# A change to a kernel

A Trainium2 kernel in raw Bass. Each change is traced through the code before it is run; then its result is given, and at the end why.

## The inputs

From the reference program:

~~~python
D_MODEL = 1024
BATCH = 1
SEQ = 256
DEPTH = 2
GROUP_WIDTH = D_MODEL // 2
D_MIX = 3 * GROUP_WIDTH
ATTN_HEADS = 4
ATTN_HEAD_DIM = GROUP_WIDTH // (2 * ATTN_HEADS)
Q_BLOCK = 128
SSD_HEAD_DIM = 64
SSD_HEADS = GROUP_WIDTH // SSD_HEAD_DIM
SSD_GROUPS = 2
SSD_STATE = 128
SSD_CONV = 4
SSD_CHUNK = 128
SSD_XBC = GROUP_WIDTH + 2 * SSD_GROUPS * SSD_STATE
SC_WIDTH = GROUP_WIDTH
SC_CONV = 3
D_FF = 2816
N_EXPERTS = 8
TOP_K = 2
D_FF_EXPERT = 3584
MOE_BLOCK = 256
EPS = 1e-6
QK_WIDTH = ATTN_HEADS * 2 * ATTN_HEAD_DIM
IN_WIDTHS = (QK_WIDTH, QK_WIDTH, ATTN_HEADS * 2 * ATTN_HEAD_DIM,
             GROUP_WIDTH, SSD_XBC, SSD_HEADS,
             SC_WIDTH, SC_WIDTH, SC_WIDTH)
IN_COLS = sum(IN_WIDTHS)
IN_SPLITS = tuple(int(v) for v in np.cumsum(IN_WIDTHS)[:-1])
kernel_name = 'hymba_style_diffattn_ssd_shortconv_moe'
~~~

The reference program's inputs, by name, type and shape:

~~~text
x: float32 [1, 256, 1024]
c: float32 [1, 1024]
w_mod: float32 [2, 1024, 6144]
b_mod: float32 [2, 6144]
norm_mix_pre: float32 [2, 1024]
norm_mix_post: float32 [2, 1024]
norm_ffn_pre: float32 [2, 1024]
norm_ffn_post: float32 [2, 1024]
w_in: float32 [2, 1024, 4616]
w_out: float32 [2, 1536, 1024]
lambda_qk: float32 [2, 4, 64]
attn_subln: float32 [2, 128]
ssd_conv_w: float32 [2, 4, 1024]
ssd_conv_b: float32 [2, 1024]
ssd_dt_bias: float32 [2, 8]
ssd_a_log: float32 [2, 8]
ssd_d: float32 [2, 8]
ssd_norm: float32 [2, 512]
sconv_w: float32 [2, 3, 512]
ffn_w1: float32 [1, 1024, 2816]
ffn_w3: float32 [1, 1024, 2816]
ffn_w2: float32 [1, 2816, 1024]
moe_router: float32 [1, 1024, 8]
moe_w1: float32 [1, 8, 1024, 3584]
moe_w3: float32 [1, 8, 1024, 3584]
moe_w2: float32 [1, 8, 3584, 1024]
~~~

## The kernel

This version passes the check below. Parts that the changes do not touch are left out, as marked.

~~~python
import math
from contextlib import ExitStack
import concourse.bass as bass
from concourse import mybir
ALU = mybir.AluOpType
ACT = mybir.ActivationFunctionType
AX = mybir.AxisListType
F32 = mybir.dt.float32
F32R = mybir.dt.float32r
I32 = mybir.dt.int32
U32 = mybir.dt.uint32
P = 128
# ... lines 13 to 16 left out
DEPTH = 2
# ... lines 18 to 26 left out
KT = D // P
# ... lines 28 to 55 left out
PARTS = 4
NMOD = 6 * PARTS
FIRST_MOD = 2 * PARTS
# ... lines 59 to 72 left out
    7: [("pt", 0), ("sc", 1), ("decay", 0)],
    8: [("pv", 0), ("pt", 1), ("sc", 2)],
    9: [("pv", 1), ("pt", 2), ("sc", 3), ("ssd", 0)],
    10: [("pv", 2), ("pt", 3), ("sc", 4), ("decay", 1)],
    11: [("pv", 3), ("pt", 4), ("sc", 5)],
    12: [("pv", 4), ("pt", 5), ("sc", 6), ("ssd", 1)],
    13: [("pv", 5), ("pt", 6), ("sc", 7)],
    14: [("pv", 6), ("pt", 7)],
    15: [("pv", 7)],
    17: [("attT", 0)],
}
BEHIND = {
    0: [("dt_sp", 0), ("conv", 0)], 1: [("conv_out", 0), ("conv", 1)], 2: [("conv_out", 1), ("cum_sub", 0), ("conv", 2)],
    3: [("conv_out", 2), ("conv", 3)], 4: [("conv_out", 3), ("tile", 0)],
    5: [("tok_out", 0)],
    6: [("exp", 0), ("pd", 0), ("tile", 1)],
    7: [("pt_out", 0), ("exp", 1), ("dec_exp", 0), ("pd", 1), ("dec_cb", 0), ("tile", 2)],
    8: [("pt_out", 1), ("pv_out", 0), ("exp", 2), ("pd", 2), ("tile", 3)],
    9: [("pt_out", 2), ("pv_out", 1), ("exp", 3), ("pd", 3), ("y", 0), ("tile", 4)],
    10: [("pt_out", 3), ("pv_out", 2), ("exp", 4), ("dec_exp", 1), ("pd", 4), ("dec_cb", 1), ("tile", 5)],
    11: [("pt_out", 4), ("pv_out", 3), ("exp", 5), ("pd", 5), ("tile", 6)],
    12: [("pt_out", 5), ("pv_out", 4), ("exp", 6), ("pd", 6), ("y", 1), ("tile", 7)],
    13: [("pt_out", 6), ("pv_out", 5), ("exp", 7), ("pd", 7), ("sconv", 0)],
    14: [("pt_out", 7), ("pv_out", 6), ("sconv_split", 0)],
    15: [("pv_out", 7), ("att_ss", 0), ("sconv", 1)],
    16: [("attnorm", 0), ("sconv_split", 1)],
    17: [("zy", 0), ("attmix", 0), ("ssdnorm", 0)],
}
WITHIN = {0: [("ssdn", 0), ("tile", 8)], 1: [("tile", 9)], 2: [("ssdT", 0), ("tile", 10)], 3: [("tile", 11)]}
# ... lines 102 to 113 stand in the diff
        small += [("S", "w1", c, 0), ("S", "w1", c, 1), ("S", "w3", c, 0), ("S", "w3", c, 1)]
        if c:
            small += [("S", "w2", c - 1, 0), ("S", "w2", c - 1, 1)]
    small += [("S", "w2", NSMALL * NCH - 1, 0), ("S", "w2", NSMALL * NCH - 1, 1)]
    slots = []
    for ch in range(NCH):
        behind = [4, 4 if ch == 0 else 5, 6, 6, 5, 4] if ch < NCH - 1 else [7, 7, 7, 7, 3, 0]
        for (kind, half), n in zip([("w1", 0), ("w1", 1), ("w3", 0), ("w3", 1), ("w2", 0), ("w2", 1)], behind):
            slots.append(("B", kind, ch, half))
            slots += small[:n]
            del small[:n]
    assert not small and len(slots) == G_SLOTS
    return slots
GROUP = group()
AT = {slot: g for g, slot in enumerate(GROUP)}
LAST_C = NSMALL * NCH - 1
def steps_at(*steps):
    table = {}
    for g, step in steps:
        table.setdefault(min(g, G_SLOTS - 1), []).append(step)
    return table
def s_at(c):
    return max(AT["S", "w3", c, 1], AT["S", "w2", c - 1, 1] if c else 0)
def b_at(ch):
    return AT["B", "w3", ch, 1] + 3
def sum_at(j):
    return AT["S", "w2", NCH * j + NCH - 1, 1]
def lag(c):
# ... lines 142 to 167 left out
def dve_rows(l, i):
    return [k for k in range(KT // PARTS) if k not in pe_rows(l, i)]
def starts(l, i):
    return not any(dve_rows(l, m) for m in range(i - i % PARTS, i))
def schedule():
    s = []
    staged = [DEPTH * (NOUT + len(WOUT_ORDER)) + 3 * NQ]
    def split(l=0):
        if staged[0]:
            staged[0] -= 1
            s.append(("split", l, 0))
    def sums(l, v):
        s.extend([("modcol", l, 2 * v), ("modcol", l, 2 * v + 1)])
    def mods(l, a, b):
        for i in range(a, b):
            if pe_rows(l, i):
                s.append(("pemod", l, i))
            if dve_rows(l, i):
                s.append(("mod", l, i))
    mods(0, 0, PARTS)
    s.append(("xn", 0, 0))
    s.append(("params", 0, 0))
    sums(0, 0)
    mods(0, PARTS, FIRST_MOD - 1)
    s.append(("pebias", 0, 0))
    mods(0, FIRST_MOD - 1, FIRST_MOD)
    s.append(("xnT", 0, 0))
    sums(0, 1)
    split()
    s.append(("modfin", 0, 0))
    for l in range(DEPTH):
        if l:
# ... lines 200 to 205 stand in the diff
                s.append(("mod",) + tiles[j] if name == "tile" else (name, l, j))
        for i in range(NOUT):
            if i == 0:
                for _ in range(1 if l else LEAD - 1):
                    split()
            s.append(("out", l, i))
            steps(BESIDE.get(i, []))
            split(l)
            if l == 0 and i == 0:
                s.append(("lam", 0, 0))
            s.extend(("modcol", l, 2 * v + half) for v, half in SUM_AT[l].get(i, []))
            steps(BEHIND.get(i, []))
            if i == max(SUM_AT[l]):
                s.append(("modfin", l, 1))
            if l and i == 14:
                steps([("tile", 8)])
# ... lines 222 to 241 stand in the diff
            whole = [tiles[m][0:1] + (tiles[m][1] // PARTS,) for m in range(PARTS - 1, len(tiles), PARTS)]
            made = summed = 0
            for q in range(NQ + 1):
                for step in (("up", q), ("gate", q), ("down", q - 1)):
                    if step[1] not in range(NQ):
                        continue
                    if step == ("down", NQ - 1):
                        s.append(("grow", l, 1))
                        s.append(("modfin", 1, 0))
                    s.append((step[0], l, step[1]))
# ... lines 252 to 258 stand in the diff
                        if summed == 2:
                            s.append(("modfin", 0, 3))
# ... lines 261 to 267 stand in the diff
WIDE = ["pre_mix", "post_mix", "pre_ffn", "post_ffn"]
RMS_OF = dict(pre_mix=D, ssd=GW // SG, attn=2 * HD, post_mix=D, pre_ffn=D, post_ffn=D)
def lam_init(layer):
    return 0.8 - 0.6 * math.exp(-0.3 * layer)
def build(nc, x, c, w_mod, b_mod, norm_mix_pre, norm_mix_post, norm_ffn_pre, norm_ffn_post,
          w_in, w_out, lambda_qk, attn_subln, ssd_conv_w, ssd_conv_b, ssd_dt_bias,
          ssd_a_log, ssd_d, ssd_norm, sconv_w, ffn_w1, ffn_w3, ffn_w2,
          moe_router, moe_w1, moe_w3, moe_w2, out):
    def k_rows(w, k0, nk, col, n):
        return w.rearrange("(t p) n -> p t n", p=P)[:, k0:k0 + nk, col:col + n]
    def out_slot(l, i):
        kind, half = OUTS[i]
        if kind in TOKEN_MAJOR:
            return k_rows(w_in[l], half * 4, 4, OFF[kind], 512)
        return k_rows(w_in[l], 0, KT, OFF[kind] + 256 * half, 256)
    def mod_tile(l, i):
        return k_rows(w_mod[l], KT // PARTS * (i % PARTS), KT // PARTS, D * (i // PARTS), D)
    SCHED = schedule()
    of_step = {"out": out_slot,
               "wout": lambda l, n: k_rows(w_out[l], 2 * WOUT_ORDER[n], 2, 0, D),
               "up": lambda l, q: k_rows(ffn_w1[0], 0, KT, q * 256, 256),
               "gate": lambda l, q: k_rows(ffn_w3[0], 0, KT, q * 256, 256),
               "down": lambda l, q: k_rows(ffn_w2[0], 2 * q, 2, 0, D)}
    staged_src = [of_step[name](l, i) for name, l, i in SCHED if name in of_step]
    ND = len(staged_src)
    staged_at = {step: k for k, step in enumerate(one for one in SCHED if one[0] in of_step)}
    stream = []
    stream_of, stream_of_mod, stream_of_pe = [], [], []
    for name, l, i in SCHED:
        if name in ("mod", "pemod"):
            if name == "pemod" or not pe_rows(l, i):
                stream.append([mod_tile(l, i), None, None])
            (stream_of_pe if name == "pemod" else stream_of_mod).append(len(stream) - 1)
            stream[-1][1 if name == "mod" else 2] = len(stream_of_pe if name == "pemod" else stream_of_mod)
        elif name == "split":
            stream.append([staged_src[len(stream_of)], None, None])
            stream_of.append(len(stream) - 1)
    NS = len(stream)
    used_by = {n: k + 1 for k, n in enumerate(stream_of)}
    assert len(stream_of) == ND and all(n in used_by for n in range(NS - RING, NS))
# ... lines 308 to 313 left out
    assert len(JOB) == JOB_SLOTS and JOB_SLOTS % MRING == 0 and G_SLOTS % MRING == 0 and JOB_SLOTS % JSTAGES == 0
# ... lines 315 to 324 left out
    with ExitStack() as ctx:
# ... lines 326 to 353 left out
        gcol = sb("gcol", [P, DEPTH, 2, KT])
# ... lines 355 to 357 left out
        ident = sb("ident", [P, P])
# ... lines 359 to 463 left out
        epick = m("epick", [P, NCOL, NE])
        larger = epick[:, 0:NE, :]
        ejobf = m("ejobf", [P, NCOL - 1])
        fold = m("fold", [P, SMALL])
        sx = m("sx", [P, KT, 2 * SMALL], F32R)
        def big(a):
            return a.rearrange("p (k n) -> p k n", k=4)[:, :, 0:BIG]
        m_big, a_big_hi, a_big_lo = big(m_act[:].rearrange("p t n -> p (t n)")), *[
            big(a[:].rearrange("p t k n -> p (t k n)")) for a in (a_hi, a_lo)]
        s_up, s_gate = gate_row[0:SMALL, :].rearrange("p (two n) -> p two n", two=2), gate_rows[0:SMALL, :, :]
        s_silu, s_act = m_silu[:, 0:FCH // 2], m_silu[:, FCH // 2:]
        s_sum, s_raw = y_back[:, 1, 0, :], y_back[:, 1, 1, :]
        b_sum = xn
        gsel = y_back[:, 1].rearrange("p t d -> p (t d)")[:, 0:(2 + NSMALL) * TT * P].rearrange(
            "p (j t n) -> p j t n", j=2 + NSMALL, t=TT)
        G_BIG2, G_BIG1, G_SMALL = 0, 1, 2
        njf = m("njf", [P, 1])
        FIRST_ROWS = (G_SMALL, G_BIG2, G_BIG1)
        LATER_ROWS = tuple(range(G_SMALL + 1, G_SMALL + NSMALL))
        ROWS_OF = FIRST_ROWS + LATER_ROWS
        def rows_n(j):
            return P if j < G_SMALL else SMALL
        def x_rows(j):
            n = ROWS_OF.index(j) % 3
            return (xg[:] if n == 0 else h_tok[:, n - 1, :])[0:rows_n(j)]
        h_rows = nc.dram_tensor("tokens", (SEQ, D), F32, kind="Internal").ap()
        y_rows = nc.dram_tensor("moe_rows", ((NCOL + 1) * P, D), F32, kind="Internal").ap()
        ps = ctx.enter_context(nc.psum_tensor("ps", [P, 8, 512], F32))
# ... lines 492 to 500 stand in the diff
        def whole_vector(n):
            l, v = n // 6, n % 6
            return 1 + max(k for k, (ll, i) in enumerate(mod_tiles) if (ll, i // PARTS) == (l, v))
        FIN_AT = {fin: n + 1 for n, fin in enumerate((l, i) for name, l, i in SCHED if name == "modfin")}
        PEB = 1
        SSDB = 3
        DTC, ACC, ALC, CBC = 0, 16, 32, 256
# ... lines 508 to 514 stand in the diff
        SUP, SGATE = 6, 7
        def ahead(job):
            return 0 if isinstance(job, int) else job * JOB_SLOTS + G_SLOTS
        def ahead_landed(job):
            return 0 if isinstance(job, int) else job * (16 * JOB_SLOTS // MRING) + 16 * G_SLOTS // MRING
        def moe_raw(i):
            p = i % MRING
            return ring[:, (NS + p) % RING, :] if p < RING else extra_raw[:]
        def moe_lo(i):
            p = i % MRING
            return ring_lo[:, (NS + p) % RING, :] if p < RING else extra_lo[:]
        def moe_landed(i):
            p = i % MRING
            n = (NS + p) % RING
            return (landed[n], 16 * (len(range(n, NS, RING)) + i // MRING + 1)) if p < RING else (
                extra_landed, 16 * (i // MRING + 1))
        PART = SLOT // 2
        def big_of(bank, f):
            return ps[:, bank + f, :].rearrange("p (k n) -> p k n", k=2)[:, :, 0:BIG]
        def small_cols(bank):
            return ps[:, bank, 0:FCH // 2]
        def parts_of(i, job=0):
            here = 0 if isinstance(job, int) else job * (2 * JOB_SLOTS) + 2 * G_SLOTS
            return [here + (ND + 2 * i + part + 1) for part in range(2)]
        def columns(part):
            return slice(part * PART, (part + 1) * PART)
        GD = ND + JOB_SLOTS
        landed = [sem(f"weights_landed{i}") for i in range(RING)]
        extra_landed = sem("extra_landed")
# ... lines 544 to 547 left out
        macc_ready = sem("macc_ready")
        mcol_done = sem("mcol_done")
# ... lines 550 to 562 left out
        mod_ready = sem("mod_ready")
        grow_done = sem("grow_done")
        grow_ready = sem("grow_ready")
# ... lines 566 to 720 left out
        def _(pool):
# ... lines 722 to 725 left out
            nc.gpsimd.memset(ident[:], 0.0)
            nc.gpsimd.drain()
            nc.gpsimd.affine_select(out=ident[:], in_=ident[:], compare_op=ALU.not_equal, fill=1.0,
# ... lines 729 to 760 left out
            assert len(cleared) == CLEARED
# ... lines 762 to 847 left out
        def _(act):
# ... lines 849 to 872 left out
            nc.scalar.copy(ident_r[:], ident[:])
# ... lines 874 to 900 left out
            for name, l, i in SCHED:
# ... lines 902 to 922 left out
                elif name == "norm":
                    n = 2 * l + i
                    act.wait_ge(mod_ready, FIN_AT[(l, 0) if i == 0 else LAST_FIN[l]])
# ... lines 926 to 959 left out
                elif name == "dec_exp":
                    act.wait_ge(row_done, 2 * l + i + 1)
                    for h in range(SH):
                        last = nc.scalar.activation(decay[:, h, :], pair(4)[:, h * P:(h + 1) * P], ACT.Exp,
# ... lines 964 to 1005 left out
                elif name == "ssdT":
                    act.wait_ge(ssdT, l + 1)
                    for j in range(4):
                        last = nc.scalar.activation(h_hi[:, 4 + j, :], pair(4)[:, j * SEQ:(j + 1) * SEQ], ACT.Identity,
# ... lines 1010 to 1012 left out
                elif name == "grow":
# ... lines 1014 to 1016 left out
                    nc.scalar.copy((gate_row if i == 0 else gate_last if l else gate_ffn)[:],
                                   pair(grow_bank(l, i))).then_inc(grow_ready, 1)
                elif name == "post":
                    if (l, i) == (0, 1):
                        act.wait_ge(rows_cleared, 16 * CLEARED)
                    for t in range(TT):
# ... lines 1023 to 1026 left out
                        square_block(l, ("post_mix", "post_ffn")[i], t, pair(4 * i + 2 * t))
# ... lines 1028 to 1068 left out
            def expert(job, first):
# ... lines 1070 to 1083 left out
                if not first:
                    act.wait_ge(st_used, ahead(job) + (ND + 1))
                    act.wait_ge(y_free, job + 1)
                    nc.scalar.copy(y_e[:], pair(YB)).then_inc(ye_out, 1)
# ... lines 1088 to 1111 left out
            for g in range(G_SLOTS):
# ... lines 1113 to 1117 left out
                for step, c in GROUP_ACT.get(g, ()):
                    if step == "y0":
                        act.wait_ge(st_used, GD)
                        act.wait_ge(y_free, 1)
                        nc.scalar.copy(y_e[:], pair(YB)).then_inc(ye_out, 1)
# ... lines 1123 to 1148 left out
                    elif step == "raw":
# ... lines 1150 to 1152 left out
                        nc.scalar.copy(s_raw, pair(YB)).then_inc(sraw_ready, 1)
                    elif step == "sum":
# ... lines 1155 to 1157 left out
                        nc.scalar.copy(s_sum[0:SMALL, :], pair(YB)[0:SMALL, :]).then_inc(ssum_out, 1)
# ... lines 1159 to 1183 left out
        def _(dve):
            nc.vector.memset(praw[:], 0.0).then_inc(zeroed, 1)
            def per_head(a):
                return a.unsqueeze(2).to_broadcast([P, SH, SP_])
# ... lines 1188 to 1223 left out
            def post_norm(l, s):
                name = ("post_mix", "post_ffn")[s]
                dve.wait_ge(grow_ready, 2 * l + s + 1)
                for t in range(TT):
                    dve.wait_ge(xs_ready, block_of(l, name, t))
                    gated(t, pair(4 * s + 2 * t), gate_ffn if s else gate_row)
# ... lines 1230 to 1232 left out
            for name, l, i in SCHED:
# ... lines 1234 to 1241 left out
                elif name == "mod":
                    n = stream_of_mod[n_macc]
                    vector = 6 * l + i // PARTS
                    dve.wait_ge(landed[n % RING], 16 * (n // RING + 1))
                    if i % PARTS == 0 and vector >= 2:
                        dve.wait_ge(mcol_done, 2 * (vector - 1))
                    w = ring[:, n % RING, :].rearrange("p (k n) -> p k n", k=KT // PARTS)
                    acc = macc[vector % 2][:]
                    for k in dve_rows(l, i):
                        kt = KT // PARTS * (i % PARTS) + k
# ... lines 1252 to 1259 left out
                elif name == "modfin":
                    first, end = FINS[l, i]
# ... lines 1262 to 1264 left out
                    nc.vector.tensor_tensor(modc[:, l, a:b], ps[:, mod_bank(l, first), a:b], bias, ALU.add)
                    nc.vector.drain()
                    for s, (pre, post) in enumerate((("pre_mix", "post_mix"), ("pre_ffn", "post_ffn"))):
# ... lines 1268 to 1271 left out
                        if a <= o + 2 * KT < b:
                            nc.vector.tensor_tensor(gcol[:, l, s], modc[:, l, o + 2 * KT:o + 3 * KT],
                                                    cols(1, GAIN[post] + KT * l, KT), ALU.mult)
                    nc.vector.drain().then_inc(mod_ready, 1)
# ... lines 1276 to 1317 left out
                elif name == "dt_sp":
                    dve.wait_ge(dt_mm, l + 1)
                    bias = small[:, DT_BIAS, SH * l:SH * (l + 1)].unsqueeze(1).to_broadcast([P, TT, SH])
# ... lines 1321 to 1346 left out
                    an = aexp[:, SH * l:SH * (l + 1)].unsqueeze(1).to_broadcast([P, TT, SH])
# ... lines 1348 to 1366 left out
                elif name == "dec_cb":
                    dve.wait_ge(dec_ready, 2 * l + i + 1)
                    for g in range(SG):
                        cb = ps[:, SSDB, CBC + g * P:CBC + (g + 1) * P].unsqueeze(1).to_broadcast([P, 4, P])
# ... lines 1371 to 1386 left out
                elif name == "ssdn":
                    r = rq(l, "ssd")
                    dve.wait_ge(rstd_ready, 2 * l + 2)
                    for t in range(TT):
                        rs = rstd[:, r, t * SG:(t + 1) * SG].unsqueeze(2).to_broadcast([P, SG, 256])
# ... lines 1392 to 1416 left out
                elif name == "sc":
# ... lines 1418 to 1424 left out
                    mk = maskq[:].rearrange("p a n -> p (a n)")[:, SEQ - n:SEQ].unsqueeze(1).to_broadcast([P, 2, n])
# ... lines 1426 to 1445 left out
                elif name == "attnorm":
                    r = rq(l, "attn")
                    dve.wait_ge(rstd_ready, 2 * l + 1)
                    for t in range(TT):
                        rs = rstd[:, r, t * HEADS:(t + 1) * HEADS].unsqueeze(2).to_broadcast([P, HEADS, P])
# ... lines 1451 to 1461 left out
                elif name == "ssdT":
                    for j in range(4):
                        if j % 2 == 0:
                            dve.wait_ge(mixh_ready, 6 * l + 5 + j // 2)
                        last = nc.vector.scalar_tensor_tensor(out=h_lo[:, 4 + j, :], in0=pair(4)[:, j * SEQ:(j + 1) * SEQ],
# ... lines 1467 to 1536 left out
            nc.vector.tensor_tensor(fold[:], ident[:, 0:SMALL], ident[:, SMALL:], ALU.add)
# ... lines 1538 to 1543 left out
            def ranks():
# ... lines 1545 to 1549 left out
                nc.vector.tensor_tensor(larger[:], key[:].unsqueeze(1).to_broadcast([P, NE, NE]),
                                        key[:].unsqueeze(2).to_broadcast([P, NE, NE]), ALU.is_gt)
# ... lines 1552 to 1567 left out
            def more_jobs():
# ... lines 1569 to 1583 left out
                nc.vector.tensor_tensor(epick[:], ohk[:], iota[:, 0:NE].unsqueeze(1).to_broadcast([P, NCOL, NE]), ALU.mult)
                nc.vector.tensor_tensor(pick[:, 0, new], ohk[:, new], cap[:].unsqueeze(1).to_broadcast([P, EXTRA, NE]), ALU.mult)
# ... lines 1586 to 1592 left out
            def by_column(table, by_expert):
                nc.vector.memset(table[:, :, NCOL:], 0.0)
                for t in range(TT):
                    nc.vector.tensor_tensor(pick[:, t], by_expert[:, t, :].unsqueeze(1).to_broadcast([P, NCOL, NE]),
# ... lines 1597 to 1600 left out
            def places_by_column():
                by_column(mskj, msk)
                by_column(posj, pose)
                nc.vector.tensor_tensor(posj[:, :, 0:NCOL], posj[:, :, 0:NCOL],
                                        shift[:].unsqueeze(1).to_broadcast([P, TT, NCOL]), ALU.subtract)
# ... lines 1606 to 1622 left out
            def back_rows():
# ... lines 1624 to 1636 left out
                nc.vector.tensor_tensor(row_of[:], pose[:], cap[:].unsqueeze(1).to_broadcast([P, TT, NE]), ALU.is_ge)
# ... lines 1638 to 1642 left out
                nc.vector.tensor_tensor(row_of[:], row_of[:], far[:].unsqueeze(1).to_broadcast([P, TT, NE]), ALU.mult)
# ... lines 1644 to 1646 left out
                nc.vector.tensor_tensor(row_of[:], row_of[:], base[:].unsqueeze(1).to_broadcast([P, TT, NE]), ALU.add)
# ... lines 1648 to 1710 left out
            for g in range(G_SLOTS):
# ... lines 1712 to 1715 left out
                for step, c in GROUP_DVE.get(g, ()):
# ... lines 1717 to 1739 left out
                    elif step == "bsum":
                        for n_half, t in enumerate(half_order(c)):
# ... lines 1742 to 1745 left out
                            part, total = pair(2 - 2 * t)[0:HALF_BIG, :], b_sum[0:HALF_BIG, t, :]
# ... lines 1747 to 1772 left out
            def to_tokens(t):
                dve.wait_ge(back_done, t + 1)
                nc.vector.tensor_tensor(y_moe[:, t, :], pair(2 * t), y_moe[:, t, :], ALU.add)
                nc.vector.drain().then_inc(ysub_done, 1)
            to_tokens(0)
            dve.wait_ge(grow_ready, 2 * DEPTH)
# ... lines 1779 to 1784 left out
        def _(pe):
# ... lines 1786 to 1793 left out
            mm = nc.tensor.matmul
            def product(dst, left, right, start, stop):
                (lh, ll), (rh, rl) = left, right
                mm(dst, lh, rh, start=start, stop=False)
                mm(dst, lh, rl, start=False, stop=False)
                return mm(dst, ll, rh, start=False, stop=stop)
            def first_product(n, dst, wh, wl):
                for k in range(KT):
                    if k % 2 == 0:
                        pe.wait_ge(hh_ready, 4 * n + k // 2 + 1)
                    mm(dst, wh[:, k, 0:P], h_hi[:, k, :], start=(k == 0), stop=False)
                    mm(dst, wl[:, k, 0:P], h_hi[:, k, :], start=False, stop=False)
                for k in range(KT):
                    if k % 2 == 0:
                        pe.wait_ge(hl_ready, 4 * n + k // 2 + 1)
                    mm(dst, wh[:, k, 0:P], h_lo[:, k, :], start=False, stop=(k == KT - 1))
# ... lines 1810 to 1813 left out
                if tile < 4:
                    return att_hi[:, tile, s], att_lo[:, tile, s]
                if tile >= 8:
                    return sc_hi[:, tile - 8, s], sc_lo[:, tile - 8, s]
                return h_hi[:, tile, s], h_lo[:, tile, s]
            def blocks_last(by_block):
                pairs = [(t, k) for k in range(2) for t in range(TT)]
                return sorted(pairs) if by_block else pairs
            def keep_busy(bank, n):
                for _ in range(n):
                    mm(ps[:, bank, :], ident_r[:], mask_r[:].unsqueeze(1).to_broadcast([P, 4, P]), start=True, stop=True)
            n_pemod = 0
            for name, l, i in SCHED:
                if name == "pemod":
                    n = stream_of_pe[n_pemod]
                    n_pemod += 1
                    pe.wait_ge(c_ready, 1)
                    pe.wait_ge(landed[n % RING], 16 * (n // RING + 1))
                    w = ring[:, n % RING, :].rearrange("p (k n) -> p k n", k=KT // PARTS)
                    o = KT * (i // PARTS)
                    for j in range(KT):
                        for k in pe_rows(l, i):
                            kt = KT // PARTS * (i % PARTS) + k
                            last = mm(ps[:, PEB, o + j:o + j + 1], w[:, k, j * P:(j + 1) * P],
                                      c_act[:, kt:kt + 1], start=(k == pe_rows(l, i)[0]), stop=(k == pe_rows(l, i)[-1]))
                    last.then_inc(pe_mod_done, 1)
                elif name == "modcol":
                    v = i // 2
                    if (l, i) == (0, 2 * FINS[0, 1][0]):
# ... lines 1843 to 1850 stand in the diff
                                  macc[(6 * l + v) % 2][:, j * P:(j + 1) * P], ones[:, 0:1], start=True, stop=True)
                    last.then_inc(mcol_done, 1)
                elif name == "params":
                    pe.wait_ge(par_landed, 14 * 16)
                    for j in range(3):
                        last = nc.tensor.transpose(ps[:, SSDB, j * P:(j + 1) * P], praw[:, j, :], ident[:])
                    last.then_inc(parT, 1)
# ... lines 1858 to 1871 stand in the diff
                            for j in range(2):
                                kt = 2 * g + j
                                last = nc.tensor.transpose(
                                    ps[:, norm_bank(l, i, g), j * SEQ + t * P:j * SEQ + (t + 1) * P],
                                    xn[:, t, kt * P:(kt + 1) * P], ident[:])
                            if t == TT - 1:
                                last.then_inc(xnT_ready, 1)
                    if n == 0:
                        pe.wait_ge(keep_ready, 1)
                        keep_busy(0, 7)
                elif name == "norm":
                    n = 2 * l + i
                    if n < 3:
                        keep_busy(0 if n == 2 else 1, (5, 2, 2)[n])
                elif name == "out":
                    kind, half = OUTS[i]
                    n = NOUT * l + i
                    if kind in TOKEN_MAJOR:
                        if half == 0 and n:
                            pe.wait_ge(proj_out, n)
                        wh, wl = weights(l, name, i)
                        for t in range(TT):
                            for k in range(4):
                                kt = 4 * half + k
                                s = slice(t * P, (t + 1) * P)
                                last = product(ps[:, t, :], (h_hi[:, kt, s], h_lo[:, kt, s]), (wh[:, k, :], wl[:, k, :]),
                                               kt == 0, kt == KT - 1)
                        last.then_inc(st_used, 1)
                    else:
                        if n >= 2:
                            pe.wait_ge(proj_out, n - 1)
                        wh, wl = weights(l, name, i)
                        for j in range(2):
                            if i == 0 and j == 0:
                                first_product(2 * l, ps[:, 0, 0:SEQ], wh, wl)
                                continue
                            s = slice(j * P, (j + 1) * P)
                            for k in range(KT):
                                last = product(ps[:, i % 2, j * SEQ:(j + 1) * SEQ], (wh[:, k, s], wl[:, k, s]),
                                               (h_hi[:, k, :], h_lo[:, k, :]), k == 0, k == KT - 1)
# ... lines 1912 to 1917 stand in the diff
                                      start=(k == 0), stop=(k == KT - 1))
                    last.then_inc(dt_mm, 1)
                elif name == "cum":
                    pe.wait_ge(dt_ready, l + 1)
                    for t in range(TT):
                        mm(ps[:, SSDB, ACC + SH * t:ACC + SH * (t + 1)], upper[:], dA[:, t, :], start=True, stop=True)
                    mm(ps[:, SSDB, ALC:ALC + SH], ones[:], dA[:, 0, :], start=True, stop=True).then_inc(cum_done, 1)
                elif name == "tok":
                    pe.wait_ge(conv_done, 4 * l + 4)
                    for t in range(TT):
                        for j in range(4):
                            nc.tensor.transpose(ps[:, 4 + t, j * P:(j + 1) * P], convT[:, j, t * P:(t + 1) * P], ident[:])
                    pe.wait_ge(cum_sub, l + 1)
                    for g in range(SG):
                        last = nc.tensor.transpose(ps[:, SSDB, CBC + g * P:CBC + (g + 1) * P], convT[:, 4 + g, 0:P], ident[:])
                    last.then_inc(tok_done, 1)
                elif name == "decay":
                    if i == 0:
                        pe.wait_ge(tok_act, l + 1)
                        pe.wait_ge(xdt_ready, l + 1)
                    else:
                        pe.wait_ge(y_out, 2 * l + 1)
                        pe.wait_ge(state_ready, l + 1)
                    for b in range(2):
                        mm(ps[:, 4 + b, :], ident_r[:], mask_r[:].unsqueeze(1).to_broadcast([P, 4, P]), start=True, stop=False)
                        for h in range(4):
                            mm(ps[:, 4 + b, h * P:(h + 1) * P], dA[:, i, 4 * b + h:4 * b + h + 1].to_broadcast([P, P]),
                               upper[:], start=False, stop=(h == 3))
                    for g in range(SG):
                        last = mm(ps[:, SSDB, CBC + g * P:CBC + (g + 1) * P], convT[:, 4 + g, i * P:(i + 1) * P],
                                  convT[:, 6 + g, i * P:(i + 1) * P], start=True, stop=True)
                    last.then_inc(row_done, 1)
                elif name == "ssd":
                    pe.wait_ge(mt_ready, 2 * l + i + 1)
                    for h in range(SH):
                        mm(ps[:, 4, h * SP_:(h + 1) * SP_], decay[:, h, :], xdt[:, i, h * SP_:(h + 1) * SP_],
                           start=True, stop=True)
                    for g in range(SG):
                        w = slice(g * 256, (g + 1) * 256)
                        if i == 0:
                            last = mm(ps[:, 5, w], b_tok[:, g, :], xdte[:, w], start=True, stop=True)
                        else:
                            last = mm(ps[:, 5, w], convT[:, 6 + g, P:2 * P], prev[:, w], start=True, stop=True)
                    last.then_inc(y_done, 1)
                elif name == "ssdT":
                    pe.wait_ge(vn_ready, l + 1)
                    for j in range(4):
                        for t in range(TT):
                            last = nc.tensor.transpose(pair(4)[:, j * SEQ + t * P:j * SEQ + (t + 1) * P],
                                                       ytok[:, t, j * P:(j + 1) * P], ident[:])
                    last.then_inc(ssdT, 1)
                elif name == "sc":
# ... lines 1970 to 1975 left out
                    for m in range(2):
                        o = slice(m * HD, (m + 1) * HD)
                        if m:
                            nc.tensor.drain()
                        last = mm(ps[:, 6, m * SEQ:m * SEQ + n], qT[o, h, t * P:(t + 1) * P], kT[o, h, 0:n],
                                  start=True, stop=True)
                    last.then_inc(sc_done, 1)
                elif name == "pt":
                    pe.wait_ge(pd_ready, NU * l + i + 1)
                    for k in range(i % TT + 1):
                        last = nc.tensor.transpose(ps[:, 7, k * P:(k + 1) * P], pd[:, i % 2, k * P:(k + 1) * P], ident[:])
                    last.then_inc(pt_done, 1)
                elif name == "pv":
                    h, t = i // TT, i % TT
                    pe.wait_ge(pt_ready, NU * l + i + 1)
                    if i == 0:
                        pe.wait_ge(proj_out, NOUT * l + NOUT_V)
                    if NU * l + i >= 1:
                        pe.wait_ge(pv_out, NU * l + i)
                    for k in range(t + 1):
                        last = mm(ps[:, 7, 256:384], ptT[:, i % 2, k * P:(k + 1) * P], v_tok[:, k, h * P:(h + 1) * P],
                                  start=(k == 0), stop=(k == t))
                    last.then_inc(pv_done, 1)
                elif name == "attT":
                    pe.wait_ge(on_ready, l + 1)
                    for t in range(TT):
                        for h in range(HEADS):
                            last = nc.tensor.transpose(ps[:, 6 + t, h * P:(h + 1) * P], o_tok[:, t, h * P:(h + 1) * P], ident[:])
# ... lines 2004 to 2019 stand in the diff
                    if i == 0:
                        pe.wait_ge(mod_ready, FIN_AT[l, 1])
                        pe.wait_ge(mt_ready, 2 * l + 2)
                    pe.wait_ge(mixl_ready, 4 * l + MIX_STEP[i])
                    wh, wl = weights(l, name, i)
                    for t, k in sorted(blocks_last(True), reverse=True) if i == 0 else blocks_last(i == 5):
                        if i == 0 and (t, k) == (0, 1):
                            pe.wait_ge(proj_out, NOUT * (l + 1))
                        for half in range(2):
                            s = slice(half * 512, (half + 1) * 512)
                            last = product(ps[:, 2 * t + half, :], mix_parts(2 * r + k, t), (wh[:, k, s], wl[:, k, s]),
                                           i == 0 and k == 1, i == 5 and k == 1)
                        if i == 5 and (t, k) == (0, 1):
                            last.then_inc(y_first, 1)
                    last.then_inc(st_used, 1)
                elif name in ("up", "gate"):
                    b = 0 if name == "up" else 1
                    if i:
                        pe.wait_ge(f_ac if b else f_sl, i)
                    wh, wl = weights(l, name, i)
                    for j in range(2):
                        if i == 0 and b == 0 and j == 0:
                            first_product(2 * l + 1, ps[:, 0, 0:SEQ], wh, wl)
                            continue
                        s = slice(j * P, (j + 1) * P)
                        for k in range(KT):
                            last = product(ps[:, b, j * SEQ:(j + 1) * SEQ], (wh[:, k, s], wl[:, k, s]),
                                           (h_hi[:, k, :], h_lo[:, k, :]), k == 0, k == KT - 1)
# ... lines 2048 to 2060 left out
            for k in range(KT):
                if k % 2 == 0:
                    pe.wait_ge((hT_ready, hTa_ready)[k // 2 % 2], 2 * (2 * DEPTH - 1) + k // 4 + 1)
                for t in range(TT):
                    last = mm(ps[:, LGB + t, 0:NE], hT[:, k, t * P:(t + 1) * P], wrt[:, k, :],
                              start=(k == 0), stop=(k == KT - 1))
            last.then_inc(lg_done, 1)
            def to_tokens(g):
                for k in range(4):
                    last = nc.tensor.transpose(ps[:, 4 + g % 2, k * P:(k + 1) * P],
                                               hT[:, (g % 2) * 4 + k, (g // 2) * P:(g // 2 + 1) * P], ident[:])
# ... lines 2072 to 2077 left out
            mm(ps[:, RB, 24:40], ones[:], msk[:, 0, :].unsqueeze(1).to_broadcast([P, TT, NE]), start=True, stop=False,
               skip_group_check=True)
            mm(ps[:, RB, 16:32], strict[:], msk[:].rearrange("p t e -> p (t e)"), start=False, stop=False, skip_group_check=True)
            mm(ps[:, RB, 32:40], ones[:], msk[:, 1, :], start=False, stop=True, skip_group_check=True).then_inc(pos_done, 1)
            pe.wait_ge(htok_h, 2)
            to_tokens(3)
            def places(job):
                pe.wait_ge(sel_ready, job + 1)
                for t in range(TT):
                    last = mm(ps[:, IDXB, 0:1], sel[:, t, :], tok_id[:, t:t + 1], start=(t == 0), stop=(t == TT - 1))
                last.then_inc(pos_ready, 1)
            def group_places(group, n):
                pe.wait_ge(gsel_ready, n)
                for j in group:
                    for t in range(TT):
                        last = mm(ps[0:rows_n(j), IDXB, j:j + 1], gsel[:, j, t, 0:rows_n(j)], tok_id[:, t:t + 1],
                                  start=(t == 0), stop=(t == TT - 1), skip_group_check=True)
                last.then_inc(gidx_done, 1)
            def gather_small(j, bank):
                pe.wait_ge(g_landed[G_SMALL + j], 16)
                for kt in range(KT):
                    last = nc.tensor.transpose(ps[:, bank, kt * SMALL:(kt + 1) * SMALL],
                                               x_rows(G_SMALL + j)[:, kt * P:(kt + 1) * P], ident[0:SMALL, 0:SMALL])
                last.then_inc(gx_done, 1)
            def gather_big(j):
                pe.wait_ge(g_landed[j], 16)
                for g in range(2):
                    for k in range(4):
                        kt = 4 * g + k
                        last = nc.tensor.transpose(ps[:, XB[g], k * P:(k + 1) * P], x_rows(j)[:, kt * P:(kt + 1) * P], ident[:])
                    last.then_inc(gx_done, 1)
            def gather(job, banks=XB):
                pe.wait_ge(xg_landed, job * 16)
                for g in range(2):
                    for k in range(4):
                        kt = 4 * g + k
                        last = nc.tensor.transpose(ps[:, banks[g], k * P:(k + 1) * P], xg[:, kt * P:(kt + 1) * P], ident[:])
                    last.then_inc(xt_done, 1)
            pe.wait_ge(sel_ready, 1)
            for g in range(2):
                pe.wait_ge(htok_h, 3 + g)
                for k in range(4):
                    kt = 4 * g + k
                    for t in range(TT):
                        last = mm(ps[:, XB[g], k * P:(k + 1) * P], h_tok[:, t, kt * P:(kt + 1) * P], sel[:, t, :],
                                  start=(t == 0), stop=(t == TT - 1))
                last.then_inc(xt_done, 1)
            def both(bank, left, rh, rl, start, stop):
                if not stop:
                    mm(ps[:, bank, :], left, rh, start=start, stop=False)
                last = mm(ps[0:SMALL, bank, :], left[:, 0:SMALL], rl, start=False, stop=False)
                return mm(ps[:, bank, :], left, rh, start=False, stop=True) if stop else last
            def small_transposes(bank, rows):
                for k in range(4):
                    for part in range(2):
                        last = mm(ps[:, bank, k * SMALL:(k + 1) * SMALL], rows[:, part, k * P:(k + 1) * P],
                                  ident[0:SMALL, 0:SMALL], start=(part == 0), stop=(part == 1), is_transpose=True)
                return last
            def expert(job, first=False):
                slot = [0]
                def job_weights(kind):
                    i = slot[0]
                    assert JOB[i][0] == kind
# ... lines 2141 to 2144 left out
                def transpose(ch):
                    pe.wait_ge(m_ac, job * NCH + (ch + 1))
                    for k in range(4):
                        last = nc.tensor.transpose(ps[:, TPB, k * P:(k + 1) * P], m_act[:, ch % 2, k * P:(k + 1) * P], ident[:])
                    last.then_inc(m_tp, 1)
# ... lines 2150 to 2199 left out
            for g, (who, kind, c, h) in enumerate(GROUP):
# ... lines 2201 to 2206 left out
                if who == "B" and kind != "w2":
                    if c and h == 0:
                        pe.wait_ge(b_out, TT * c)
                    for k in range(4):
# ... lines 2211 to 2214 left out
                        for f in range(4):
                            dst = big_of(0 if kind == "w1" else 2, f // 2)[:, f % 2].rearrange("p (t n) -> p t n", t=TT)
                            cols = slice(f * P, (f + 1) * P)
                            mm(dst, wh[:, k, cols], x_hi, start=(kt == 0 and f % 2 == 0), stop=False, skip_group_check=True)
                            mm(dst, wh[:, k, cols], x_lo, start=False, stop=False, skip_group_check=True)
                            last = mm(dst, wl[:, k, cols], x_hi, start=False, stop=(kt == KT - 1), skip_group_check=True)
# ... lines 2221 to 2268 left out
                for step, c in GROUP_PE.get(g, ()):
# ... lines 2270 to 2278 left out
                    elif step == "sum":
                        pe.wait_ge(sraw_ready, c + 1)
                        for half in range(2):
                            last = mm(ps[0:SMALL, YB + half, :], fold[:], s_raw[:, half * 512:(half + 1) * 512],
# ... lines 2283 to 2291 left out
            for t in range(TT):
                last = nc.tensor.transpose(ps[:, IDXB, t * P:(t + 1) * P], sel[:, t, :], ident[:])
# ... lines 2294 to 2298 left out
            for t in range(TT):
                for half in range(2):
                    last = mm(ps[:, 2 * t + half, :], selT[:, t, :], y_e[:, half * 512:(half + 1) * 512],
# ... lines 2302 to 2308 left out
def kernel(**inputs):
# ... lines 2310 to 2315 left out
    for name in _INS:
        a = _np.ascontiguousarray(inputs[name])
        arrays[f"in_{name}_dram"] = a
        args.append(nc.dram_tensor(f"in_{name}_dram", a.shape, _mybir.dt.from_np(a.dtype), kind="ExternalInput").ap())
    for i, (shape, dtype) in enumerate(_OUTS):
        dt = _mybir.dt.from_np(_np.dtype(dtype))
        args.append(nc.dram_tensor(f"out_{i}_dram", shape, dt, kind="ExternalOutput").ap())
# ... lines 2323 to 2325 left out
~~~

## The check

Each version is built for the chip and then run in the instruction-level simulator with its race detector on. The run must end, and the outputs must be finite and agree with the reference within bounds. A version can fail by a data race, a semaphore race, a deadlock, NaN or inf, wrong values, a read of memory that it has not written, or a refusal by the build. The simulator fills memory that was never written with NaN and refuses most reads of bytes that still belong to an earlier tile.

## Change 1, to the kernel above

~~~diff
--- before.py
+++ after.py
@@ -102,12 +102,11 @@
 TILES = {"mix0": [(0, i) for i in range(8, 20)],
          "ffn": [(0, i) for i in range(20, 24)] + [(1, i) for i in range(15)],
          "mix1": [(1, i) for i in range(15, 24)]}
-LATE = (0, 4)
+LATE = {(0, 4): 6, (1, 2): 3, (1, 5): 6}
 SUM_AT = {0: {11: [(2, 0)], 12: [(2, 1)], 14: [(3, 0)], 15: [(3, 1)]},
-          1: {7: [(3, 0)], 8: [(3, 1)], 11: [(4, 0)], 12: [(4, 1)], 16: [(5, 0), (5, 1)]}}
-LATE_SUM_AT = 4
+          1: {7: [(3, 0)], 8: [(3, 1)], 11: [(4, 0)], 12: [(4, 1)]}}
 FINS = {(0, 0): (0, 2), (0, 1): (2, 4), (0, 2): (4, 5), (0, 3): (5, 6),
-        (1, 0): (0, 3), (1, 1): (3, 6)}
+        (1, 0): (0, 2), (1, 3): (2, 3), (1, 1): (3, 5), (1, 2): (5, 6)}
 def group():
     small = []
     for c in range(NSMALL * NCH):
@@ -200,6 +199,8 @@
             s.append(("xn", l, 0))
             s.append(("xnT", l, 0))
         s.append(("norm", l, 0))
+        if l:
+            s.append(("modfin", l, 3))
         tiles = TILES["mix%d" % l]
         def steps(names):
             for name, j in names:
@@ -222,20 +223,18 @@
         for n in range(len(WOUT_ORDER)):
             if n == 5:
                 s.append(("grow", l, 0))
-                if l:
-                    s.append(("grow", l, 1))
             s.append(("wout", l, n))
             if n < len(WOUT_ORDER) - 1:
                 split(l)
-            if l == 0 and n == LATE_SUM_AT:
-                sums(*LATE)
             steps(one for one in WITHIN.get(n, []) if one[0] != "tile" or l == 0)
-        if l == 0:
-            s.append(("modfin", l, 2))
+        sums(l, 5 if l else 4)
         s.append(("post", l, 0))
+        s.append(("modfin", l, 2))
         s.append(("xn", l, 1))
         s.append(("xnT", l, 1))
         s.append(("norm", l, 1))
+        if l:
+            s.append(("grow", l, 1))
         split(l)
         if l == 0:
             tiles = TILES["ffn"]
@@ -252,7 +251,7 @@
                     if step != ("down", NQ - 1):
                         split(l)
                     done = 3 * q + ("up", "gate", "down").index(step[0])
-                    if summed < 2 * len(whole) and done >= 5 * (PARTS * (summed // 2) + PARTS - 1) // 3 + 3 + summed % 2:
+                    if summed < 2 * len(whole) - 2 and done >= 5 * (PARTS * (summed // 2) + PARTS - 1) // 3 + 3 + summed % 2:
                         v = whole[summed // 2]
                         s.append(("modcol", v[0], 2 * v[1] + summed % 2))
                         summed += 1
@@ -261,7 +260,8 @@
                     if made < len(tiles) and done >= 5 * made // 3:
                         s.append(("mod",) + tiles[made])
                         made += 1
-            assert summed == 2 * len(whole) and made == len(tiles)
+            assert summed == 2 * len(whole) - 2 and made == len(tiles)
+            sums(*whole[-1])
             s.append(("post", l, 1))
     return s
 RMS = ["pre_mix", "ssd", "attn", "post_mix", "pre_ffn", "post_ffn"]
@@ -492,9 +492,7 @@
         def pair(b):
             return ps[:, b:b + 2, :].rearrange("p b n -> p (b n)")
         def mod_bank(l, v):
-            if (l, v) == LATE:
-                return 6
-            return 3 if l and v < FINS[1, 0][1] else 2
+            return LATE[l, v] if (l, v) in LATE else 3 if l and v < FINS[1, 0][1] else 2
         mod_order = [(l, i) for name, l, i in SCHED if name == "modcol"]
         assert mod_order == [(l, i) for l in range(DEPTH) for i in range(12)]
         mod_tiles = [(l, i) for name, l, i in SCHED if name == "mod"]
@@ -508,7 +506,7 @@
         def norm_bank(l, s, g):
             return (1, 2, 4, 5)[g] if (l, s) == (1, 0) else 4 + g
         def grow_bank(l, i):
-            return 4 if i == 0 else 6 if l else 0
+            return 4 if i == 0 else 0
         LGB, RB = 2, 3
         UPB, GATEB, TPB, YB = 0, 1, 2, 4
         XB, IDXB = [3, 6], 7
@@ -1843,8 +1841,10 @@
                         pe.wait_ge(mod_ready, 1)
                     if (l, i) == (0, 2 * FINS[0, 3][0]):
                         pe.wait_ge(x_ready, TT)
-                    if (l, v) == LATE:
+                    if mod_bank(l, v) == 6:
                         pe.wait_ge(mixl_ready, 4 * l + 3)
+                    if (l, v) == (1, 2):
+                        pe.wait_ge(mod_ready, FIN_AT[1, 0])
                     pe.wait_ge(macc_ready, whole_vector(6 * l + v))
                     for j in range(4 * (i % 2), 4 * (i % 2) + 4):
                         last = mm(ps[:, mod_bank(l, v), KT * v + j:KT * v + j + 1],
@@ -1858,14 +1858,14 @@
                 elif name == "xnT":
                     n = 2 * l + i
                     if i == 1:
-                        pe.wait_ge(grow_ready, 4 if l else 1)
+                        pe.wait_ge(grow_ready, 3 if l else 1)
                     elif l:
                         pe.wait_ge(grow_ready, 2)
                     for t in range(TT):
                         if n:
                             if n == 2:
                                 pe.wait_ge(mod_ready, FIN_AT[1, 0])
-                            keep_busy(0 if t or n == 2 else 7, 4 if t else 18)
+                            keep_busy(0 if t or n == 2 else 7, 4 if t else 9)
                         for g in range(4):
                             if g % 2 == 0:
                                 pe.wait_ge(xn_ready, 2 * (TT * n + t) + g // 2 + 1)
@@ -1912,6 +1912,8 @@
                         last.then_inc(st_used, 1)
                 elif name == "dt":
                     pe.wait_ge(wdt_landed[l], 16)
+                    if l:
+                        pe.wait_ge(mod_ready, FIN_AT[1, 3])
                     for t in range(TT):
                         for k in range(KT):
                             last = mm(ps[:, SSDB, DTC + SH * t:DTC + SH * (t + 1)], hT[:, k, t * P:(t + 1) * P], wdt[:, l, k, :],
@@ -2004,16 +2006,16 @@
                     last.then_inc(attT, 1)
                 elif name == "grow":
                     if i == 0:
-                        pe.wait_ge(mod_ready, FIN_AT[(0, 1) if l == 0 else (1, 0)])
+                        pe.wait_ge(mod_ready, FIN_AT[(0, 1) if l == 0 else (1, 3)])
                         pe.wait_ge(mixl_ready, 4 * l + 4)
                     elif l == 0:
                         pe.wait_ge(mod_ready, FIN_AT[0, 3])
                         pe.wait_ge(f_ac, NQ)
                     else:
-                        pe.wait_ge(mod_ready, FIN_AT[1, 1])
+                        pe.wait_ge(mod_ready, FIN_AT[1, 2])
                     for j in range(KT):
-                        last = mm(pair(grow_bank(l, i))[:, j * P:(j + 1) * P], gcol[:, l, i, j:j + 1].to_broadcast([P, P]),
-                                  ident[:], start=True, stop=True)
+                        last = nc.tensor.transpose(pair(grow_bank(l, i))[:, j * P:(j + 1) * P],
+                                                   gcol[:, l, i, j:j + 1].to_broadcast([P, P]), ident[:])
                     last.then_inc(grow_done, 1)
                 elif name == "wout":
                     r = WOUT_ORDER[i]
~~~

### Trace

1. The hunks, in order.
- H1: `LATE` becomes a dict (vector (0,4) bank 6, (1,2) bank 3, (1,5) bank 6). Vector 5 leaves `SUM_AT[1]`. Layer 1 `FINS` is split in four.
- H2: `modfin(1,3)` follows `norm(1,0)`.
- H3: `sums(l, 5 if l else 4)` moves behind the last `wout`, `modfin(l,2)` behind `post(l,0)`, `grow(1,1)` behind `norm(1,1)`.
- H4, H5: the sums of `whole[-1]` move to just before `post(0,1)`.
- H6: `mod_bank` reads `LATE`.
- H7: `grow_bank(1,1)` goes from 6 to 0.
- H8: `modcol` waits on `mixl_ready` and `mod_ready`.
- H9: the `grow_ready` wait of `xnT(1,1)` goes from 4 to 3, and `keep_busy` shrinks from 18 to 9.
- H10: `dt` of layer 1 waits on `mod_ready`.
- H11: `grow` waits change, and the matmul becomes a transpose.

2. Order and counts. The ffn tiles end at (1,14), so `whole` is (0,5), (1,0), (1,1), (1,2), taken at m = 3, 7, 11, 15. The loop now sums six halves and `sums(1,2)` follows, so `mod_order` keeps vectors 0 to 5 per layer. The `modfin` order is (0,0), (0,1), (0,2), (0,3), (1,0), (1,3), (1,1), (1,2), which gives `FIN_AT` 1 to 8. The largest threshold left is summed = 5: 5·11//3 + 4 = 22, below the 25 that the old loop needed for summed = 6. Both asserts hold.

3. `sums(1,2)` into bank 3. TensorE waits for `mod_ready` ≥ `FIN_AT[1,0]` = 5. `modfin(1,0)` reads bank 3, columns 0 to 16, and is scheduled at `("down", NQ-1)`, earlier on VectorE. It needs only the sums of (1,0) and (1,1), which TensorE issued before. The write to columns 16 to 24 is therefore ordered after that read, with no cycle. `post(0,1)` reads `pair(4)` and `pair(6)`, not bank 3.

4. `modfin(1,3)` reads bank 3. The next TensorE writer of bank 3 (`SSDB`) is `dt`, which now waits for 6. `xnT(1,0)` uses banks 1, 2, 4, 5, and `keep_busy` and `out` use banks 0 and 1. The H10 wait closes this read.

5. `macc` reuse deadlock? `mod(1,16)` has vector 10 and waits for `mcol_done` ≥ 18, which includes `modcol(1,2)`, now issued before `post(0,1)`. `mod(1,12)` waits for 16, the sums of (1,1). Both counts come from earlier TensorE steps.

6. `sums(l, ·)` into bank 6. The wait `mixl_ready` ≥ 4l+3 is extended to (1,5), so bank 6 is written after the mix step that count stands for; its incrementing lines are left out. `post(l,0)` reads banks 0 to 3. `modfin(l,2)` reads bank 6 on VectorE before `xn(l,1)` in schedule order. `xnT(l,1)` writes bank 6 at g = 2, behind `xn_ready`, and `keep_busy(7, …)` touches bank 7 only. Who increments `xn_ready` is left out. If VectorE does, the `drain` that ends `modfin` orders the read first.

7. `xnT(1,1)` waits for `grow_ready` ≥ 3. The increments come from grow (0,0), (0,1), (1,0), (1,1), all on ScalarE in that order. Value 3 is the copy out of `pair(4)`, which the transposes then overwrite. The old 4 would deadlock, since `grow(1,1)` now comes later on TensorE, so the new value is right.

8. `norm(1,1)` on ScalarE waits for `FIN_AT[LAST_FIN[l]]`. The definition of `LAST_FIN` is left out. If its layer 1 entry is (1,1), value 7 covers vectors 3 and 4, which this norm needs. `modfin(1,2)` at 8 covers vector 5 only.

9. `grow(1,1)` writes `pair(0)`, banks 0 and 1. Earlier readers are `post(1,0)`: ScalarE `square_block` on `pair(0)` and VectorE `gated`. TensorE waits for `mod_ready` ≥ 8, raised by the drain of `modfin(1,2)`, which follows `post(1,0)` on VectorE. VectorE's `gated(t)` waited on `xs_ready` for the square, so the ScalarE read is covered as well. `keep_busy(0, 4)` at t = 1 is on the same engine, and the Trainium skill, page "TensorE: Matmul & The Clock Gate", states that matmuls start and end in program order.

10. The ScalarE copy of `pair(0)` into `gate_last` now runs just before the routing code. Which TensorE writes come next? The logits go to banks 2 and 3, `to_tokens` to banks 4 and 5, the `msk` matmuls (`RB`) to bank 3, the first gather to banks 3 and 6. The first write to bank 0 is the expert's up product (`UPB` = 0). In the old schedule the `grow_ready` ≥ 4 wait of `xnT` ordered all of these after the copy, and that wait is gone. The remaining path is indirect. `pe.wait_ge(htok_h, 3 + g)` precedes the expert. If ScalarE increments `htok_h`, its steps after the schedule loop follow the copy on its queue. Those increments are in lines left out, so this suspicion stays open.

11. `gate_last` itself. The only printed reader guard is `dve.wait_ge(grow_ready, 2 * DEPTH)`, value 4, still raised by this copy. The allocation of `gate_last` is left out, so overlap with a buffer live during routing cannot be tested.

12. `grow(1,0)` waits for 6 and reads `gcol[:, 1, 0]`. That is written when `a <= o + 2*KT < b`: with a = 16, b = 24 and o = 0 the test holds in `modfin(1,3)`. For `gcol[:, 1, 1]`, a = 40, b = 48 and o + 16 = 40, written in `modfin(1,2)`. Each write precedes its read. The pre-gain branch for s = 0 needs vector 1, inside (0,2), and for s = 1 vector 4, inside (3,5); those lines are left out.

13. The transpose. The input is in[p, n] = gcol[p, j], shape [128, 128], fp32. Its transpose is out[n, p] = gcol[p, j]. The old matmul gave out[m, n] = Σ lhsT[p, m]·ident[p, n] = gcol[n, j], the same values. The output is a 128-column fp32 slice of one bank (j = 0 to 3 in the first, 4 to 7 in the second). The Trainium skill, page "PSUM — Partial Sum Buffer", says transposes packed into one bank with the first flag are fine because nothing accumulates. The same page gives the engine's transpose output as the input dtype, fp32 here, which matches `ps`. Whether a step-0 input is legal in transpose mode, the Trainium skill does not say.

14. `keep_busy` at 9 instead of 18 writes the same banks fewer times and feeds no semaphore.

15. Weighing. No printed line gives a certain fault: the counts agree, no wait forms a cycle, and the transposed values are equal. Two possible faults remain. The first met would be a refusal of the step-0 transpose operand. The second is a race between the ScalarE read of banks 0 and 1 in `grow(1,1)` and the expert's first write, the riskiest new access. Its front side is closed by `pe.wait_ge(mod_ready, FIN_AT[1, 2])`, and its far side is expected to be closed by `pe.wait_ge(htok_h, 3 + g)`. The forecast is a pass, with a data race as the likeliest failure.

Verdict before the run: it passes the check (chance of passing: 62 in 100).

### Result

The version passed the check. It also gave the right result on a Trainium2 chip.

## Why change 1 passed

A near version failed with a data race:

~~~text
PsumBankConflict: PSUM bank conflict (core 0): DVE READ(ps) and the earlier PE WRITE(ps) both use PSUM bank 3, partitions 0-31, and nothing orders them: the earlier instruction is PE instruction #2528 and engine DVE is only synchronized with PE instructions through #2495.
Prior Instruction I-11440 :  PE Matmult wait:S[macc_ready]>=35 out=[dt.float32@ps_set+1552:[[4096, 128], [1, 1]]] in=[dt.float32@ones_set:[[128, 128], [1, 1]], dt.float32@gate_last_set:[[1024, 128], [1, 128]]] start_tensor_calc=True stop_tensor_calc=True tile_size=(128, 128) tile_position=(0, 0) 
[cut]
~~~

From that version to this one:

~~~diff
--- before.py
+++ after.py
@@ -1844,4 +1844,6 @@
                     if mod_bank(l, v) == 6:
                         pe.wait_ge(mixl_ready, 4 * l + 3)
+                    if (l, v) == (1, 2):
+                        pe.wait_ge(mod_ready, FIN_AT[1, 0])
                     pe.wait_ge(macc_ready, whole_vector(6 * l + v))
                     for j in range(4 * (i % 2), 4 * (i % 2) + 4):
~~~

The easiest place to break was the moved sums of vector (1,2). They are now issued by `sums(*whole[-1])` after the FFN loop, and `LATE` keeps them in bank 3. `modfin(1,0)` reads `ps[:, mod_bank(l, first), a:b]` in that same bank on VectorE. With `FINS[1, 0]` cut to `(0, 2)` it covers columns 0 to 16 only and has no reason to wait for the sums that write columns 16 to 24.

The line `pe.wait_ge(mod_ready, FIN_AT[1, 0])`, value 5, holds TensorE until the drain that ends `modfin(1,0)`. The near version lacks it. There I-11440 waits on `S[macc_ready]>=35` and writes at `ps_set+1552`, which is 3·512 + 16: bank 3, column 16, the first sum of (1,2). The VectorE reader is not named. It is likely `modfin(1,0)`, synchronized with TensorE only through #2495, while the write is #2528.

The rule is in the message and in the Trainium skill, page "PSUM — Partial Sum Buffer": two engines must not use one bank and quadrant at once, even on disjoint columns. The two agree. In the kernel before the change `FINS[1, 0]` was `(0, 3)`, so that read needed these sums first. The near version on a chip: not run.

The trace in hindsight. Step 3 decided it: it tied `FIN_AT[1,0]` = 5 to the bank 3 read of `modfin(1,0)`, the likely pair of the near version's message. One number in step 2 is false: for summed = 6 the old loop needed 5·15//3 + 3 = 28, not 25. Its conclusion stands, since 22 is below 28 too. Step 15 named the copy in `grow(1,1)` as the riskiest access, while the near run failed at bank 3.

Steps 3, 6, 8, 9, 10, 11 and 12 leaned on left-out lines, step 13 on an unstated rule. The result settles these. The build accepted the step-0 transpose input and the chip gave right values. The race detector found no unordered pair at banks 0, 1 or 6, or at `gate_last`, so the passing version has neither suspected fault. Which line orders the expert's first write is not printed.

To carry over. When a TensorE write is moved or a group of PSUM columns is split between two VectorE reads, check each reader of the same bank, not only of the same columns, for a semaphore path to or from that write.
